# One transformer block: mixed token mixers, output projection and convolutional gated feed-forward

A Trainium2 kernel in Tile, and a series of changes to it. Each change is traced through the code, then its result is given.

Every large product goes through `group`, which streams weight chunks, splits them into float32r high and low parts and issues three matmuls per weight block into four PSUM tiles. Each `group` over eight chunks advances a block clock by 32 ticks, and `at` books attention, recurrence and normalisation work to be written at those ticks. The PE runs in code order under `tc.manual_schedule`, while the other engines are scheduled by readiness and priority. The first phase forms the mixer outputs; the second projects them, adds the residual, runs the feed-forward part and writes the output. Slots of tags such as `mm`, `pa`, `big`, `q1` and `f1` decide how far work may run ahead.

## The inputs

The reference program's inputs, by name, type and shape:

~~~text
x: float32 [1, 512, 2048]
norm_gains: float32 [1, 4, 2048]
w_in: float32 [1, 2048, 5632]
w_out: float32 [1, 2048, 2048]
rel_bias: float32 [32, 4]
diff_lambda: float32 [1, 4, 64]
diff_subln_g: float32 [1, 128]
lru_conv_w: float32 [1, 4, 512]
lru_conv_b: float32 [1, 512]
lru_w_gate: float32 [1, 2, 8, 64, 64]
lru_b_gate: float32 [1, 2, 512]
lru_lambda: float32 [1, 512]
sc_conv_w: float32 [1, 3, 512]
ffn_w_up: float32 [1, 2048, 8192]
ffn_conv_w: float32 [1, 3, 8192]
ffn_w_down: float32 [1, 4096, 2048]
~~~

## The kernel

This version passes the check below.

~~~python
from contextlib import ExitStack
import numpy as np
import concourse.bass as bass
import concourse.tile as tile
from concourse import mybir
from concourse._compat import with_exitstack
F32 = mybir.dt.float32
F32R = mybir.dt.float32r
AF = mybir.ActivationFunctionType
ALU = mybir.AluOpType
PSUM = bass.MemoryType.PSUM
DRAM = bass.MemoryType.DRAM
P = 128
S = 512
D = 2048
KT = D // P
FF = 2 * D
EPS = 1e-6
AHEAD = 1000000
ALL = slice(0, S)
HALVES = (slice(0, S // 2), slice(S // 2, S))
NEG = -1e30
LAM_INIT = 0.8 - 0.6
PC = {}
_n = 0
for _name, _w in (("g", 64), ("lru_w", 16), ("lru_b", 4), ("b_gate", 8), ("lam", 4), ("sc_w", 12),
                  ("ffn_w", 192), ("sub_g", 1), ("dl", 256), ("rel", 4)):
    PC[_name] = _n
    _n += _w
NPAR = _n
CI, CT, C1, CJ, CH = 0, 128, 256, 384, 512
NCON = CH + 640
KB = {0: (0, 512), 1: (512, 384), 3: (896, 128), 2: (1024, 256)}
BANKS = ((0, 512, (0,)), (512, 512, (1, 3)), (1024, 256, (2,)))
@with_exitstack
def trunk(ctx: ExitStack, tc: tile.TileContext, xT, params, consts, wgate, w_in, w_out, w_up, w_dn, out):
    nc = tc.nc
    V, A, G, T = nc.vector, nc.scalar, nc.gpsimd, nc.tensor
    ctx.enter_context(tc.manual_schedule(engines={mybir.EngineType.PE}))
    const = ctx.enter_context(tc.tile_pool(name="const", bufs=1))
    act = ctx.enter_context(tc.tile_pool(name="act", bufs=1))
    wp = ctx.enter_context(tc.tile_pool(name="wp", bufs=3))
    big = ctx.enter_context(tc.tile_pool(name="big", bufs=16))
    dram = ctx.enter_context(tc.tile_pool(name="dram", bufs=1, space=DRAM))
    mm = ctx.enter_context(tc.tile_pool(name="mm", bufs=4, space=PSUM))
    pa = ctx.enter_context(tc.tile_pool(name="pa", bufs=4, space=PSUM))
    def mm_tile():
        return mm.tile([P, S], F32, name="mm")
    def pa_tile():
        return pa.tile([P, S], F32, name="pa")
    par = const.tile([P, NPAR], F32, name="par")
    with tc.high_priority(offset=AHEAD):
        nc.sync.dma_start(out=par[:, 0:64], in_=params[:, 0:64])
    con = const.tile([P, CH], F32, name="con")
    eps = const.tile([P, 1], F32, name="eps")
    V.memset(eps, EPS)
    ident = con[:, CI:CI + P]
    ones = con[:, C1:C1 + P]
    flip = con[:, CJ:CJ + P]
    def pc(name, i=0):
        return par[:, PC[name] + i:PC[name] + i + 1]
    def gain(i, k):
        return pc("g", i * KT + k)
    A.preload_act_table_set("natural_log_exp_and_others")
    def chunk(src, pieces=1):
        with tc.high_priority(offset=AHEAD):
            raw = wp.tile([P, 2, S], F32, name="w_raw")
            hi = wp.tile([P, 2, S], F32R, name="w_hi")
            lo = wp.tile([P, 2, S], F32R, name="w_lo")
            for i in range(pieces):
                sl = slice(2 * i // pieces, 2 * (i + 1) // pieces)
                nc.sync.dma_start(out=raw[:, sl], in_=src[:, sl])
                A.copy(out=hi[:, sl], in_=raw[:, sl])
                V.tensor_tensor(out=lo[:, sl], in0=raw[:, sl], in1=hi[:, sl].bitcast(F32), op=ALU.subtract)
        return hi, lo
    beside = {}
    clock = [0]
    def at(block, fn):
        assert block >= clock[0], (block, clock[0])
        beside.setdefault(block, []).append(fn)
    def tick():
        clock[0] += 1
        for fn in beside.pop(clock[0], ()):
            fn()
    def flush():
        while beside:
            tick()
    def matmul3(ps, sh, sl, mh, ml, first, last):
        T.matmul(ps, lhsT=sh, rhs=mh, start=first, stop=False)
        T.matmul(ps, lhsT=sh, rhs=ml, start=False, stop=False)
        T.matmul(ps, lhsT=sl, rhs=mh, start=False, stop=last)
    def group(chunks, hi, lo, order, evac, pool_tile=mm_tile, ts=ALL, before=None, tokens_out=False):
        n = len(chunks)
        w = ts.stop - ts.start
        pss = [pool_tile()[:, 0:w] for _ in range(4)]
        for c in range(n):
            if before is not None:
                before(c)
            fine = before is not None and c == 0
            wh, wl = chunk(chunks[c], 2 if fine else 1)
            for u, kk in ([(u, kk) for kk in range(2) for u in range(4)] if fine else
                          [(u, kk) for u in range(4) for kk in range(2)]):
                us = slice(u * P, (u + 1) * P)
                k = order[2 * c + kk]
                first, last = c == 0 and kk == 0, c == n - 1 and kk == 1
                if tokens_out:
                    matmul3(pss[u], hi[k][:, us], lo[k][:, us], wh[:, kk], wl[:, kk], first, last)
                else:
                    matmul3(pss[u], wh[:, kk, us], wl[:, kk, us], hi[k][:, ts], lo[k][:, ts], first, last)
                if last:
                    with tc.high_priority(offset=AHEAD):
                        more = evac(u, pss[u])
                    if more is not None:
                        more()
                if kk == 1:
                    tick()
    def split(src, hi, lo, scale=None):
        if scale is None:
            A.copy(out=hi, in_=src)
            V.tensor_tensor(out=lo, in0=src, in1=hi.bitcast(F32), op=ALU.subtract)
        else:
            A.activation(out=hi, in_=src, func=AF.Copy, scale=scale)
            V.scalar_tensor_tensor(out=lo, in0=src, scalar=scale, in1=hi.bitcast(F32),
                                   op0=ALU.mult, op1=ALU.subtract)
    def rstd_of(ss, n, dst, tmp):
        w = dst.shape[-1]
        v = tmp()[:, 0:w]
        V.tensor_scalar(out=v, in0=ss, scalar1=1.0 / n, scalar2=EPS, op0=ALU.mult, op1=ALU.add)
        y = tmp()[:, 0:w]
        A.activation(out=y, in_=ss, func=AF.Ln, scale=1.0 / n, bias=eps)
        A.activation(out=y, in_=y, func=AF.Exp, scale=-0.5)
        V.tensor_tensor(out=v, in0=v, in1=y, op=ALU.mult)
        V.tensor_tensor(out=v, in0=v, in1=y, op=ALU.mult)
        V.tensor_scalar(out=v, in0=v, scalar1=-0.5, scalar2=1.5, op0=ALU.mult, op1=ALU.add)
        V.tensor_tensor(out=dst, in0=v, in1=y, op=ALU.mult)
    held_back = []
    def traced():
        return len(nc.cur_bb.bb.instructions)
    def after_act(mark):
        held_back[:] = [i for i in list(nc.cur_bb.bb.instructions)[mark:] if type(i).__name__ == "InstActivation"]
    def order_act(ins):
        for i in held_back:
            if i.name != ins.ins.name:
                tc.add_manual_dep(ins.ins, i.name, mybir.DependencyInfo(
                    mybir.DependencyClass.NoSync, mybir.DependencyReason.DATA), reason="table sets")
        return ins
    act_h = [act.tile([P, S], F32R, name=f"ah{k}") for k in range(KT)]
    act_l = [act.tile([P, S], F32R, name=f"al{k}") for k in range(KT)]
    natural = list(range(KT))
    y_d = [dram.tile([P, S], F32, name=f"y_d{k}") for k in range(KT)]
    x1_d = [dram.tile([P, 4, S], F32, name=f"x1_d{q}") for q in range(4)]
    f_d = dram.tile([4, 640], F32, name="f_d")
    with ExitStack() as ph:
        t2p = ph.enter_context(tc.tile_pool(name="t2p", bufs=8))
        t5p = ph.enter_context(tc.tile_pool(name="t5p", bufs=6))
        ph1 = ph.enter_context(tc.tile_pool(name="ph1", bufs=1))
        sm = ph.enter_context(tc.tile_pool(name="sm", bufs=4))
        def t2(dt=F32):
            return t2p.tile([P, S], dt, name="t2")
        def t515():
            return t2p.tile([P, 515], F32, name="t515", bufs=2)
        def t5(dt=F32):
            return t5p.tile([P, 1280], dt, name="t5")
        def big_tile(dt=F32):
            return big.tile([P, S], dt, name="big")
        ssum = ph1.tile([P, S], F32, name="ssum")
        def load_x(c):
            with tc.high_priority(offset=AHEAD):
                xr = t5()[:, 0:2 * S].rearrange("p (k t) -> p k t", k=2)
                if c > 0:
                    nc.sync.dma_start(out=xr, in_=xT[2 * c:2 * c + 2].rearrange("k p t -> p k t"))
                for kk in range(2):
                    k = 2 * c + kk
                    if c == 0:
                        nc.sync.dma_start(out=xr[:, kk], in_=xT[k])
                    split(xr[:, kk], act_h[k], act_l[k], gain(0, k))
                for kk in range(2):
                    sq = t2()
                    A.activation(out=sq, in_=xr[:, kk], func=AF.Square)
                    if c + kk == 0:
                        G.tensor_copy(out=ssum, in_=sq)
                    else:
                        G.tensor_tensor(out=ssum, in0=ssum, in1=sq, op=ALU.add)
        wg = ph1.tile([P, 8, P], F32, name="wg")
        tri_r = const.tile([P, P], F32R, name="tri_r")
        ones_r = const.tile([P, P], F32R, name="ones_r")
        rstd0 = ph1.tile([P, S], F32, name="rstd0")
        rstd0q = ph1.tile([P, S], F32, name="rstd0q")
        rcol = ph1.tile([P, 4], F32, name="rcol")
        def load_consts():
            nc.sync.dma_start(out=par[:, 64:NPAR], in_=params[:, 64:NPAR])
            nc.sync.dma_start(out=con, in_=consts[:, 0:CH])
            nc.sync.dma_start(out=wg, in_=wgate)
            A.copy(out=tri_r, in_=con[:, CT:CT + P])
            A.copy(out=ones_r, in_=ones)
        def norm0():
            ps = pa_tile()
            T.matmul(ps, lhsT=ones, rhs=ssum, start=True, stop=True)
            with tc.high_priority(offset=AHEAD):
                rstd_of(ps, D, rstd0, t2)
            V.tensor_scalar(out=rstd0q, in0=rstd0, scalar1=0.125, scalar2=0.0, op0=ALU.mult, op1=ALU.add)
        def norm0_columns():
            ps = pa_tile()
            for tb in range(4):
                T.matmul(ps[:, tb:tb + 1], lhsT=rstd0[:, tb * P:(tb + 1) * P], rhs=ident[:, 0:1],
                         start=True, stop=True)
            V.tensor_copy(out=rcol, in_=ps[:, 0:4])
        def first(c):
            for n in ((0, 1) if c == 0 else (c + 1,) if c < 7 else ()):
                load_x(n)
            if c == 2:
                load_consts()
        at(25, norm0)
        at(50, norm0_columns)
        def in_group(g, evac, order=natural, **kw):
            group([w_in[g, c] for c in range(8)], act_h, act_l, order, evac, **kw)
        def mul_rstd(dst, ps, r=None):
            V.tensor_tensor(out=dst, in0=ps, in1=rstd0 if r is None else r, op=ALU.mult)
        def store_y(k, y):
            nc.sync.dma_start(out=y_d[k], in_=y)
        def lru_group(pair, before=None):
            xs, gs = {}, {}
            def evac(u, ps):
                b = 2 * pair + u // 2
                if u % 2 == 0:
                    xs[b] = t515()
                    V.memset(xs[b][:, 0:3], 0.0)
                    mul_rstd(xs[b][:, 3:515], ps)
                else:
                    gs[b] = big_tile()
                    mul_rstd(gs[b], ps)
            in_group(pair, evac, before=before)
            return xs, gs
        lru0 = lru_group(0, first)
        negb = ph1.tile([P, 8], F32, name="negb")
        V.tensor_scalar(out=negb, in0=par[:, PC["b_gate"]:PC["b_gate"] + 8], scalar1=-1.0, scalar2=0.0,
                        op0=ALU.mult, op1=ALU.add)
        lam_ap = par[:, PC["lam"]:PC["lam"] + 4]
        sp8 = ph1.tile([P, 4], F32, name="sp8")
        nsp8 = ph1.tile([P, 4], F32, name="nsp8")
        la_e = ph1.tile([P, 4], F32, name="la_e")
        la_s = ph1.tile([P, 4], F32, name="la_s")
        la_q = ph1.tile([P, 4], F32, name="la_q")
        la_m = ph1.tile([P, 4], F32, name="la_m")
        V.scalar_tensor_tensor(out=la_e, in0=lam_ap, scalar=-1.0, in1=lam_ap, op0=ALU.mult, op1=ALU.max)
        A.activation(out=la_e, in_=la_e, func=AF.Exp, scale=-1.0)
        V.tensor_scalar(out=la_s, in0=la_e, scalar1=2.0, scalar2=0.0, op0=ALU.add, op1=ALU.add)
        V.reciprocal(out=la_s, in_=la_s)
        V.tensor_tensor(out=la_s, in0=la_s, in1=la_e, op=ALU.mult)
        V.tensor_tensor(out=la_q, in0=la_s, in1=la_s, op=ALU.mult)
        V.memset(la_m, 1.0 / 17)
        for n in (15, 13, 11, 9, 7, 5, 3, 1):
            V.tensor_tensor(out=la_m, in0=la_m, in1=la_q, op=ALU.mult)
            V.tensor_scalar(out=la_m, in0=la_m, scalar1=1.0 / n, scalar2=0.0, op0=ALU.add, op1=ALU.add)
        V.tensor_tensor(out=la_m, in0=la_m, in1=la_s, op=ALU.mult)
        V.tensor_scalar(out=la_e, in0=lam_ap, scalar1=-1.0, scalar2=0.0, op0=ALU.mult, op1=ALU.max)
        V.scalar_tensor_tensor(out=sp8, in0=la_m, scalar=2.0, in1=la_e, op0=ALU.mult, op1=ALU.add)
        V.tensor_scalar(out=sp8, in0=sp8, scalar1=8.0, scalar2=0.0, op0=ALU.mult, op1=ALU.add)
        V.tensor_scalar(out=nsp8, in0=sp8, scalar1=-1.0, scalar2=0.0, op0=ALU.mult, op1=ALU.add)
        lm = ph1.tile([P, 2], F32, name="lm")
        lmp = ph1.tile([P, 128], F32, name="lmp")
        dl = PC["dl"]
        for i in range(2):
            V.tensor_tensor(out=lmp[:, i * 64:(i + 1) * 64], in0=par[:, dl + 128 * i:dl + 128 * i + 64],
                            in1=par[:, dl + 128 * i + 64:dl + 128 * i + 128], op=ALU.mult)
            V.reduce_sum(out=lm[:, i:i + 1], in_=lmp[:, i * 64:(i + 1) * 64], axis=mybir.AxisListType.X)
        A.activation(out=lm, in_=lm, func=AF.Exp)
        lam = ph1.tile([P, 1], F32, name="lam")
        V.scalar_tensor_tensor(out=lam, in0=lm[:, 0:1], scalar=LAM_INIT, in1=lm[:, 1:2],
                               op0=ALU.add, op1=ALU.subtract)
        gsub = ph1.tile([P, 1], F32, name="gsub")
        V.tensor_scalar(out=gsub, in0=pc("sub_g"), scalar1=1.0 - LAM_INIT, scalar2=0.0,
                        op0=ALU.mult, op1=ALU.add)
        def lru(pair, xs, gs):
            t0 = clock[0]
            mark = traced()
            keep = {}
            blocks = (2 * pair, 2 * pair + 1)
            def conv():
                for b in blocks:
                    order_act(A.activation(out=gs[b], in_=gs[b], func=AF.Gelu_apprx_tanh))
                after_act(mark)
                for b in blocks:
                    xb = xs[b]
                    xc = t2()
                    V.tensor_scalar(out=xc, in0=xb[:, 0:512], scalar1=pc("lru_w", 4 * b), scalar2=pc("lru_b", b),
                                    op0=ALU.mult, op1=ALU.add)
                    for j in range(1, 4):
                        V.scalar_tensor_tensor(out=xc, in0=xb[:, j:j + 512], scalar=pc("lru_w", 4 * b + j), in1=xc,
                                               op0=ALU.mult, op1=ALU.add)
                    keep[b] = xc
            def gates(b):
                xc = keep[b]
                sig = []
                for gi in range(2):
                    ps = pa_tile()
                    T.matmul(ps, lhsT=wg[:, gi * 4 + b, :], rhs=xc, start=True, stop=True)
                    e = big_tile()
                    order_act(A.activation(out=e, in_=ps, func=AF.Exp, scale=-1.0,
                                           bias=negb[:, gi * 4 + b:gi * 4 + b + 1]))
                    V.tensor_scalar(out=e, in0=e, scalar1=1.0, scalar2=0.0, op0=ALU.add, op1=ALU.add)
                    V.reciprocal(out=e, in_=e)
                    sig.append(e)
                a = big_tile()
                A.activation(out=a, in_=sig[0], func=AF.Exp, scale=nsp8[:, b:b + 1])
                th = sig[0]
                A.activation(out=th, in_=sig[0], func=AF.Tanh, scale=sp8[:, b:b + 1])
                V.tensor_tensor(out=xc, in0=xc, in1=sig[1], op=ALU.mult)
                a2 = sig[1]
                V.tensor_tensor(out=a2, in0=a, in1=a, op=ALU.mult)
                V.scalar_tensor_tensor(out=a2, in0=a2, scalar=1.0, in1=th, op0=ALU.add, op1=ALU.mult)
                keep[b] = (a, a2, xc)
            def scan():
                after_act(mark)
                for b in blocks:
                    a, a2, xc = keep[b]
                    order_act(A.activation(out=a2, in_=a2, func=AF.Sqrt))
                    V.tensor_tensor(out=xc, in0=xc, in1=a2, op=ALU.mult)
                    V.tensor_tensor_scan(out=a, data0=a, data1=xc, initial=0.0, op0=ALU.mult, op1=ALU.add)
                    y = t2()
                    V.tensor_tensor(out=y, in0=a, in1=gs[b], op=ALU.mult)
                    store_y(8 + b, y)
                after_act(mark)
            at(t0 + 1, conv)
            at(t0 + 9, lambda: gates(blocks[0]))
            at(t0 + 13, lambda: gates(blocks[1]))
            at(t0 + 22, scan)
        lru(0, *lru0)
        lru(1, *lru_group(1))
        TT = [ph1.tile([P, S], F32, name=f"TT{h}") for h in range(4)]
        def bias_values():
            onehot = t5()[0:32, 0:640]
            nc.sync.dma_start(out=onehot, in_=consts[0:32, CH:CH + 640])
            fb = t5()[0:4, 0:640]
            for c0, cw in ((0, 512), (512, 128)):
                ps = pa_tile()
                T.matmul(ps[0:4, 0:cw], lhsT=par[0:32, PC["rel"]:PC["rel"] + 4], rhs=onehot[:, c0:c0 + cw],
                         start=True, stop=True)
                V.tensor_copy(out=fb[:, c0:c0 + cw], in_=ps[0:4, 0:cw])
            nc.sync.dma_start(out=f_d, in_=fb)
        at(clock[0] + 26, bias_values)
        def qk_group(g, dst):
            def evac(u, ps):
                t = big_tile()
                mul_rstd(t, ps, rstd0q if u % 2 == 0 else rstd0)
                dst.setdefault(u // 2, []).append(t)
            in_group(g, evac)
        def v_group(g, dst):
            def evac(u, ps):
                t = big_tile()
                A.activation(out=t, in_=ps, func=AF.Copy, scale=rcol[:, u:u + 1])
                dst.append(t)
            in_group(g, evac, tokens_out=True)
        def stick(t0, pr, e, q, k, vs):
            rows = slice(64 * e, 64 * e + 64)
            h = 2 * pr + e
            st = {}
            def mask(t, kb):
                off = KB[kb][0]
                G.affine_select(out=t[:, off:off + P], in_=t[:, off:off + P], pattern=[[1, P]],
                                compare_op=ALU.is_gt, fill=0.0, base=0, channel_multiplier=-1)
            def logits(bank):
                c0, cw, kbs = BANKS[bank]
                if not st:
                    for n in ("na", "sp", "ls"):
                        st[n] = t5()
                    st["sh"], st["sl"] = t5(F32R), t5(F32R)
                na, sp, ls, sh, sl = (st[n] for n in ("na", "sp", "ls", "sh", "sl"))
                z = pa_tile()
                for kb in kbs:
                    off, w = KB[kb]
                    T.matmul(z[:, off - c0:off - c0 + w], lhsT=k[rows, kb * P:(kb + 1) * P],
                             rhs=q[rows, kb * P:512], start=kb == kbs[0], stop=kb == kbs[-1])
                cs = slice(c0, c0 + cw)
                with tc.issue_after(pre[0].ins):
                    A.activation(out=na[:, cs], in_=z[:, 0:cw], func=AF.Abs)
                    A.activation(out=na[:, cs], in_=na[:, cs], func=AF.Exp, scale=-1.0)
                    A.activation(out=na[:, cs], in_=na[:, cs], func=AF.Ln, bias=1.0)
                V.scalar_tensor_tensor(out=sp[:, cs], in0=z[:, 0:cw], scalar=0.0, in1=na[:, cs],
                                       op0=ALU.max, op1=ALU.add)
                for kb in kbs:
                    mask(sp, kb)
                V.scalar_tensor_tensor(out=ls[:, cs], in0=z[:, 0:cw], scalar=0.0, in1=na[:, cs],
                                       op0=ALU.min, op1=ALU.subtract)
                A.copy(out=sh[:, cs], in_=sp[:, cs])
                V.tensor_tensor(out=sl[:, cs], in0=sp[:, cs], in1=sh[:, cs].bitcast(F32), op=ALU.subtract)
            def sums(bank):
                c0, cw, kbs = BANKS[bank]
                cum = pa_tile()
                todo = []
                for kb in kbs:
                    off, w = KB[kb]
                    for part in (st["sh"], st["sl"]):
                        todo.append((off - c0, w, tri_r, part[:, off:off + w]))
                        for k2 in range(kb + 1, 4):
                            o2, w2 = KB[k2]
                            todo.append((off - c0 + w - w2, w2, ones_r, part[:, o2:o2 + w2]))
                for n, (o0, w, stat, mv) in enumerate(todo):
                    T.matmul(cum[:, o0:o0 + w], lhsT=stat, rhs=mv, start=n == 0, stop=n == len(todo) - 1)
                ls = st["ls"][:, c0:c0 + cw]
                V.tensor_tensor(out=ls, in0=ls, in1=cum[:, 0:cw], op=ALU.subtract)
                with tc.issue_after(pre[0].ins):
                    A.activation(out=ls, in_=ls, func=AF.Exp)
                for kb in kbs:
                    mask(st["ls"], kb)
            def values():
                o = pa_tile()
                for kb in range(4):
                    off, w = KB[kb]
                    T.matmul(o[rows, kb * P:512], lhsT=vs[kb][:, 64 * h:64 * h + 64],
                             rhs=st["ls"][:, off:off + w], start=kb == 0, stop=kb == 3)
                if e == 0:
                    ys[pr] = t2()
                A.copy(out=ys[pr][rows], in_=o[rows])
                if e == 1:
                    store_y(pr, ys.pop(pr))
            for n, bank in enumerate((1, 2, 0)):
                at(t0 + n, lambda bank=bank: logits(bank))
            for n, bank in enumerate((2, 1, 0)):
                at(t0 + 7 + n, lambda bank=bank: sums(bank))
            at(t0 + 13, values)
        pre = []
        def preload():
            pre.append(order_act(A.preload_act_table_set("natural_log_exp_and_others")))
        at(clock[0] + 26, preload)
        ys, vs = {}, []
        v_group(2, vs)
        t0 = 0
        for g, prs in ((3, (0, 1)), (4, (2, 3))):
            qk = {}
            qk_group(g, qk)
            t0 = max(t0, clock[0] + 2)
            for i, pr in enumerate(prs):
                for e in range(2):
                    stick(t0, pr, e, qk[i][0], qk[i][1], vs)
                    t0 += 12
        hks = {}
        def bias_load(h):
            hks[h] = t2()
            fv = f_d[h:h + 1, 0:1]
            nc.sync.dma_start(out=hks[h], in_=bass.AP(fv.tensor, fv.offset, [[1, P], [1, S]]))
        def bias_flip(h):
            ps = pa_tile()
            T.matmul(ps, lhsT=flip, rhs=hks.pop(h), start=True, stop=True)
            V.tensor_copy(out=TT[h], in_=ps)
            V.memset(TT[h][0:64, 448:512], NEG)
        def diff(t0, h, q, k, vd):
            st = {}
            def probs(i):
                w = P * (i + 1)
                p, rs = [], []
                for m in range(2):
                    rows = slice(64 * m, 64 * m + 64)
                    lg = pa_tile()
                    T.matmul(lg[:, 0:w], lhsT=q[rows, i * P:(i + 1) * P], rhs=k[rows, 0:w], start=True, stop=True)
                    pt = t2()
                    mx = sm.tile([P, 4], F32, name="mx")
                    V.tensor_tensor_reduce(out=pt[:, 0:w], in0=lg[:, 0:w], in1=TT[h][:, 512 - w:512], scale=1.0,
                                           scalar=-3.0e38, op0=ALU.add, op1=ALU.max, accum_out=mx[:, 0:1])
                    V.tensor_scalar(out=mx[:, 1:2], in0=mx[:, 0:1], scalar1=-1.0, scalar2=0.0,
                                    op0=ALU.mult, op1=ALU.add)
                    with tc.issue_after(pre[0].ins):
                        A.activation(out=pt[:, 0:w], in_=pt[:, 0:w], func=AF.Exp, bias=mx[:, 1:2],
                                     accum_out=mx[:, 2:3])
                    V.reciprocal(out=mx[:, 3:4], in_=mx[:, 2:3])
                    p.append(pt)
                    rs.append(mx)
                V.tensor_tensor(out=rs[1][:, 3:4], in0=rs[1][:, 3:4], in1=lam, op=ALU.mult)
                V.tensor_scalar(out=p[1][:, 0:w], in0=p[1][:, 0:w], scalar1=rs[1][:, 3:4], scalar2=0.0,
                                op0=ALU.mult, op1=ALU.add)
                V.scalar_tensor_tensor(out=p[0][:, 0:w], in0=p[0][:, 0:w], scalar=rs[0][:, 3:4], in1=p[1][:, 0:w],
                                       op0=ALU.mult, op1=ALU.subtract)
                st["p", i] = p[0]
            def flips(i):
                w = P * (i + 1)
                ps = pa_tile()
                for kb in range(i + 1):
                    T.transpose(out=ps[:, kb * P:(kb + 1) * P], in_=st["p", i][:, kb * P:(kb + 1) * P], identity=ident)
                st["at", i] = t2()
                A.copy(out=st["at", i][:, 0:w], in_=ps[:, 0:w])
            def values(i):
                if i == 0:
                    st["o"] = pa_tile()
                for kb in range(i + 1):
                    T.matmul(st["o"][:, i * P:(i + 1) * P], lhsT=vd[kb][:, h * P:(h + 1) * P],
                             rhs=st["at", i][:, kb * P:(kb + 1) * P], start=kb == 0, stop=kb == i)
                if i == 3:
                    st["ot"], st["sq"] = t2(), t2()
                    A.copy(out=st["ot"], in_=st["o"])
                    A.activation(out=st["sq"], in_=st["o"], func=AF.Square)
            def norm():
                ps = pa_tile()
                T.matmul(ps, lhsT=ones, rhs=st["sq"], start=True, stop=True)
                with tc.issue_after(pre[0].ins):
                    rstd_of(ps, P, st["sq"], t2)
                V.scalar_tensor_tensor(out=st["ot"], in0=st["ot"], scalar=gsub, in1=st["sq"],
                                       op0=ALU.mult, op1=ALU.mult)
                store_y(4 + h, st["ot"])
            for i in range(4):
                at(t0 + 7 * i, lambda i=i: probs(i))
                at(t0 + 7 * i + 8, lambda i=i: flips(i))
                at(t0 + 7 * i + 12, lambda i=i: values(i))
            at(t0 + 36, norm)
        for h in range(4):
            at(clock[0] + 4 + 2 * h, lambda h=h: bias_load(h))
            at(clock[0] + 14 + 2 * h, lambda h=h: bias_flip(h))
        vd = []
        v_group(5, vd)
        for g, hs in ((6, (0, 1)), (7, (2, 3))):
            qk = {}
            qk_group(g, qk)
            t0 = max(t0, clock[0] + 2)
            for i, h in enumerate(hs):
                diff(t0, h, qk[i][0], qk[i][1], vd)
                t0 += 28
        sc, y_sc = {}, {}
        def sc_done(b):
            cb, xb, bb = sc[("c", b)], sc[("x", b)], sc[("b", b)]
            V.tensor_tensor(out=cb[:, 3:515], in0=cb[:, 3:515], in1=xb, op=ALU.mult)
            t = t2()
            V.tensor_scalar(out=t, in0=cb[:, 1:513], scalar1=pc("sc_w", 3 * b), scalar2=0.0,
                            op0=ALU.mult, op1=ALU.add)
            for j in (1, 2):
                V.scalar_tensor_tensor(out=t, in0=cb[:, 1 + j:513 + j], scalar=pc("sc_w", 3 * b + j), in1=t,
                                       op0=ALU.mult, op1=ALU.add)
            V.tensor_tensor(out=bb, in0=t, in1=bb, op=ALU.mult)
            y_sc[12 + b] = bb
        for gi, units in enumerate(SC_ORDER):
            def evac(u, ps, units=units):
                kind, b = units[u]
                if kind == "c":
                    t = t515()
                    V.memset(t[:, 0:3], 0.0)
                    mul_rstd(t[:, 3:515], ps)
                else:
                    t = big_tile()
                    mul_rstd(t, ps)
                sc[(kind, b)] = t
            in_group(8 + gi, evac, Y_ORDER if gi == 2 else natural)
            done = [b for b in range(4) if all((kd, b) in sc for kd in "cxb")]
            for b in done:
                sc_done(b)
                for kd in "cxb":
                    sc.pop((kd, b))
        assert not beside
        with tc.high_priority(offset=AHEAD):
            for k in Y_ORDER:
                if k in y_sc:
                    yr = y_sc[k]
                elif k % 2 == 0:
                    pair = t5()
                    for kk in range(2):
                        nc.sync.dma_start(out=pair[:, kk * S:(kk + 1) * S], in_=y_d[k + kk])
                    yr = pair[:, 0:S]
                else:
                    yr = pair[:, S:2 * S]
                split(yr, act_h[k], act_l[k])
    with ExitStack() as ph:
        t2p = ph.enter_context(tc.tile_pool(name="t2f", bufs=8))
        ffp = ph.enter_context(tc.tile_pool(name="ffp", bufs=2))
        ph2 = ph.enter_context(tc.tile_pool(name="ph2", bufs=1))
        def t2(dt=F32):
            return t2p.tile([P, S], dt, name="f2")
        def t1(dt=F32):
            return t2p.tile([P, S // 2], dt, name="f1", bufs=3)
        class SumSq:
            def __init__(self, tag="q2", bufs=4, direct=1):
                self.n, self.tag, self.bufs, self.direct, self.last = 0, tag, bufs, direct, []
                self.acc = ph2.tile([P, S // 2], F32, name="ss", bufs=4)
            def add(self, src):
                sq = t2p.tile([P, S // 2], F32, name=self.tag, bufs=self.bufs)
                A.activation(out=sq, in_=src, func=AF.Square)
                if self.n == 0:
                    self.first = sq
                elif self.n < KT - self.direct:
                    G.tensor_tensor(out=self.acc, in0=self.first if self.n == 1 else self.acc, in1=sq, op=ALU.add)
                else:
                    self.last.append(sq)
                self.n += 1
                return self.n == KT
            def rstd(self, dst):
                ps = pa_tile()[:, 0:S // 2]
                terms = [self.acc] + self.last
                for n, t in enumerate(terms):
                    T.matmul(ps, lhsT=ones, rhs=t, start=n == 0, stop=n == len(terms) - 1)
                with tc.high_priority(offset=AHEAD):
                    rstd_of(ps, D, dst, t1)
        rstd1 = ph2.tile([P, S], F32, name="rstd1")
        rstd2 = ph2.tile([P, S], F32, name="rstd2")
        rstd3 = ph2.tile([P, S], F32, name="rstd3")
        ss1 = [SumSq("q1", 4), SumSq("q1", 4)]
        mg = {}
        xs = [ffp.tile([P, 4, S], F32, name="gh" if q % 2 == 0 else "gl") for q in range(4)]
        for q in range(4):
            nc.sync.dma_start(out=xs[q], in_=xT[4 * q:4 * q + 4].rearrange("k p t -> p k t"))
        def residual(hf):
            ts = HALVES[hf]
            ss1[hf].rstd(rstd1[:, ts])
            ss2 = SumSq()
            for k in range(KT):
                x1 = xs[k // 4][:, k % 4, ts]
                m = mg[k][:, ts]
                V.tensor_tensor(out=m, in0=m, in1=rstd1[:, ts], op=ALU.mult)
                V.tensor_tensor(out=x1, in0=x1, in1=m, op=ALU.add)
                split(x1, act_h[k][:, ts], act_l[k][:, ts], gain(2, k))
            for k in range(KT):
                ss2.add(xs[k // 4][:, k % 4, ts])
            at(clock[0] + 72, lambda: ss2.rstd(rstd2[:, ts]))
            if hf == 1:
                for q in range(4):
                    nc.sync.dma_start(out=x1_d[q], in_=xs[q])
        def out_group(g, hfs, ts, pool_tile):
            def evac(u, ps):
                k = 4 * g + u
                if k not in mg:
                    mg[k] = big.tile([P, S], F32, name="big")
                A.activation(out=mg[k][:, ts], in_=ps, func=AF.Copy, scale=gain(1, k))
                for hf in hfs:
                    if ss1[hf].add(ps if len(hfs) == 1 else ps[:, HALVES[hf]]):
                        at(clock[0] + 4, lambda: residual(hf))
            group([w_out[g, c] for c in range(8)], act_h, act_l, Y_ORDER, evac, pool_tile, ts)
        for g in range(2):
            out_group(g, (0, 1), ALL, mm_tile)
        for hf in range(2):
            for g in range(2, 4):
                out_group(g, (hf,), HALVES[hf], mm_tile if g == 2 else pa_tile)
        NJ = FF // S
        Gs = {}
        def up(j):
            ub, conv = {}, {}
            def evac(half, u, ps, ts):
                if ts.start == 0:
                    ub[half, u] = ffp.tile([P, 514], F32, name="ub", bufs=8)
                    V.memset(ub[half, u][:, 0:2], 0.0)
                t = ub[half, u]
                V.tensor_tensor(out=t[:, 2 + ts.start:2 + ts.stop], in0=ps, in1=rstd2[:, ts], op=ALU.mult)
                return (lambda: conv_glu(half, u)) if ts.stop == S else None
            def conv_glu(half, u):
                t = ub[half, u]
                ch = 3 * (half * 32 + 4 * j + u)
                y = t2()
                V.tensor_scalar(out=y, in0=t[:, 0:512], scalar1=pc("ffn_w", ch), scalar2=0.0,
                                op0=ALU.mult, op1=ALU.add)
                for i in (1, 2):
                    V.scalar_tensor_tensor(out=y, in0=t[:, i:i + 512], scalar=pc("ffn_w", ch + i), in1=y,
                                           op0=ALU.mult, op1=ALU.add)
                if half == 0:
                    mark = traced()
                    A.activation(out=y, in_=y, func=AF.Gelu_apprx_tanh)
                    after_act(mark)
                    conv[u] = y
                else:
                    V.tensor_tensor(out=y, in0=y, in1=conv[u], op=ALU.mult)
                    split(y, gh[:, u], gl[:, u])
            gh = ffp.tile([P, 4, S], F32R, name="gh")
            gl = ffp.tile([P, 4, S], F32R, name="gl")
            for ts in (HALVES if j == 0 else (ALL,)):
                for half in range(2):
                    group([w_up[8 * half + j, c] for c in range(8)], act_h, act_l, natural,
                          lambda u, ps, half=half, ts=ts: evac(half, u, ps, ts),
                          mm_tile if half == 0 else pa_tile, ts)
            Gs[j] = ([gh[:, i] for i in range(4)], [gl[:, i] for i in range(4)])
        acc = [None] * KT
        ss3 = [SumSq(), SumSq("q1", 4, 4)]
        def down_group(j, g, ts, hf=None):
            def evac(u, ps):
                k = 4 * g + u
                if j == 0:
                    acc[k] = big.tile([P, S], F32, name="big")
                    A.copy(out=acc[k], in_=ps)
                else:
                    V.tensor_tensor(out=acc[k][:, ts], in0=acc[k][:, ts], in1=ps, op=ALU.add)
                return (lambda: squares(hf, k)) if hf is not None else None
            def squares(hf, k):
                if ss3[hf].add(acc[k][:, ts]):
                    at(clock[0] + 4, lambda: finish(hf))
            gh, gl = Gs[j]
            group([w_dn[j, g, c] for c in range(2)], gh, gl, [0, 1, 2, 3], evac,
                  mm_tile if g % 2 == 0 else pa_tile, ts)
        def finish(hf):
            ts = HALVES[hf]
            ss3[hf].rstd(rstd3[:, ts])
            for k in range(KT):
                if k % 2 == 0:
                    o = t2().rearrange("p (k t) -> p k t", k=2)
                t = acc[k][:, ts]
                V.scalar_tensor_tensor(out=t, in0=t, scalar=gain(3, k), in1=rstd3[:, ts],
                                       op0=ALU.mult, op1=ALU.mult)
                (G if hf == 1 and k % 8 < 5 else V).tensor_tensor(out=o[:, k % 2], in0=t, in1=x1s[k][:, ts],
                                                                  op=ALU.add)
                if k % 2 == 1:
                    nc.sync.dma_start(out=out[hf, k // 2], in_=o)
        up(0)
        for j in range(NJ - 1):
            up(j + 1)
            for g in range(4):
                down_group(j, g, ALL)
        x1s = [act.tile([P, S], F32, name=f"ah{k}") for k in range(KT)]
        for k in range(KT):
            nc.sync.dma_start(out=x1s[k], in_=x1_d[k // 4][:, k % 4])
        order_act(A.preload_act_table_set("natural_log_exp_and_others"))
        for hf in range(2):
            for g in range(4):
                down_group(NJ - 1, g, HALVES[hf], hf)
        flush()
Y_ORDER = [8, 9, 10, 11, 0, 1, 2, 3, 4, 5, 6, 7, 12, 13, 14, 15]
SC_ORDER = (
    (("c", 0), ("x", 0), ("b", 0), ("c", 1)),
    (("x", 1), ("b", 1), ("c", 2), ("x", 2)),
    (("b", 2), ("c", 3), ("x", 3), ("b", 3)),
)
def _buckets():
    starts = [(-1200, 15), (-90, 14), (-63, 13), (-45, 12), (-31, 11), (-22, 10), (-15, 9), (-11, 8)]
    starts += [(-i, i) for i in range(7, 0, -1)] + [(0, 0)] + [(i, 16 + i) for i in range(1, 8)]
    starts += [(8, 24), (12, 25), (16, 26), (23, 27), (32, 28), (46, 29), (64, 30), (91, 31)]
    rel = np.arange(-511, 129)
    out = np.zeros(rel.shape, np.int64)
    for first, b in starts:
        out[rel >= first] = b
    return out
def _constants():
    c = np.zeros((P, NCON), np.float32)
    i = np.arange(P)
    c[i, CI + i] = 1.0
    c[:, CT:CT + P] = i[:, None] > i[None, :]
    c[:, C1:C1 + P] = 1.0
    c[i, CJ + P - 1 - i] = 1.0
    b = _buckets()
    c[b, CH + np.arange(640)] = 1.0
    return c
def _chunks(w, groups):
    k, n = w.shape
    w4 = w.reshape(k // 256, 2, P, n // P, P)
    return np.ascontiguousarray(
        np.stack([w4[:, :, :, list(g), :].transpose(0, 2, 1, 3, 4).reshape(k // 256, P, 2, 512) for g in groups]))
def _layout(x, norm_gains, w_in, w_out, rel_bias, diff_lambda, diff_subln_g, lru_conv_w, lru_conv_b,
            lru_w_gate, lru_b_gate, lru_lambda, sc_conv_w, ffn_w_up, ffn_conv_w, ffn_w_down):
    cols = lambda a: np.asarray(a).reshape(-1, P).T
    par = np.zeros((P, NPAR), np.float32)
    def put(name, a):
        par[:a.shape[0], PC[name]:PC[name] + a.shape[1]] = a
    put("g", np.concatenate([cols(norm_gains[0, i]) for i in range(4)], axis=1))
    taps = lambda w: w.T.reshape(-1, P, w.shape[0]).transpose(1, 0, 2).reshape(P, -1)
    put("lru_w", taps(lru_conv_w[0]))
    put("lru_b", cols(lru_conv_b[0]))
    put("b_gate", np.concatenate([cols(lru_b_gate[0, i]) for i in range(2)], axis=1))
    put("lam", cols(lru_lambda[0]))
    put("sc_w", taps(sc_conv_w[0]))
    put("ffn_w", taps(ffn_conv_w[0]))
    put("sub_g", diff_subln_g[0].reshape(P, 1))
    put("dl", np.broadcast_to(diff_lambda[0].reshape(1, 256), (P, 256)))
    put("rel", rel_bias)
    wg = np.zeros((P, 8, P), np.float32)
    for g in range(2):
        for n in range(8):
            r = 64 * (n % 2)
            wg[r:r + 64, g * 4 + n // 2, r:r + 64] = lru_w_gate[0, g, n]
    B = {n: 4 * i for i, n in enumerate(("sq", "sk", "sv", "dq", "dk", "dv", "lx", "lg", "b", "c", "x"))}
    two = lambda p, q, i: (B[p] + i, B[q] + i, B[p] + i + 1, B[q] + i + 1)
    four = lambda p: tuple(B[p] + i for i in range(4))
    groups = [two("lx", "lg", 0), two("lx", "lg", 2), four("sv"), two("sq", "sk", 0), two("sq", "sk", 2),
              four("dv"), two("dq", "dk", 0), two("dq", "dk", 2)]
    groups += [tuple(B[kd] + b for kd, b in u) for u in SC_ORDER]
    win = _chunks(w_in[0], groups)
    y_pairs = [k // 2 for k in Y_ORDER[::2]]
    win[10] = win[10][y_pairs]
    nat = lambda n: [tuple(range(4 * i, 4 * i + 4)) for i in range(n)]
    dn = _chunks(ffn_w_down[0], nat(4))
    return {
        "xT": np.ascontiguousarray(x[0].T).reshape(KT, P, S),
        "params": par,
        "consts": _constants(),
        "wgate": wg,
        "w_in": win,
        "w_out": np.ascontiguousarray(_chunks(w_out[0], nat(4))[:, y_pairs]),
        "w_up": _chunks(ffn_w_up[0], nat(16)),
        "w_dn": np.ascontiguousarray(dn.reshape(4, 8, 2, P, 2, 512).transpose(1, 0, 2, 3, 4, 5)),
    }
def kernel(**inputs):
    import concourse.bacc as bacc
    from concourse.bass_utils import run_bass_kernel_spmd
    named = _layout(**{k: np.asarray(v) for k, v in inputs.items()})
    nc = bacc.Bacc("TRN2", target_bir_lowering=False, num_devices=1, dynamic_dma_scratch_size=1024)
    arrays, args = {}, []
    for name, a in named.items():
        arrays[f"in_{name}_dram"] = a
        args.append(nc.dram_tensor(f"in_{name}_dram", a.shape, mybir.dt.from_np(a.dtype), kind="ExternalInput").ap())
    args.append(nc.dram_tensor("out_0_dram", (2, KT // 2, P, 2, S // 2), F32, kind="ExternalOutput").ap())
    with tile.TileContext(nc) as tc:
        trunk(tc, *args)
    r = run_bass_kernel_spmd(nc, [arrays], core_ids=[0])
    got = r.results[0]["out_0_dram"]
    return np.ascontiguousarray(got.transpose(0, 4, 1, 3, 2)).reshape(1, S, D)
~~~

## The check

Each version is built for the chip and then run in the instruction-level simulator with its race detector on. The run must end, and the outputs must be finite and agree with the reference within bounds. A version can fail by a data race (a PSUM bank conflict among them), a semaphore race, a deadlock, NaN or inf, wrong values, a read of memory that it has not written, or a refusal by the build. The simulator fills memory that was never written with NaN and refuses most reads of bytes that still belong to an earlier tile. Tile gives a tile its slot at its first write; tiles of one tag take their slots in the order in which the code first writes them, while other ready work may be reordered; a deadlock over slots is found when the kernel is built.

## Change 1, to the kernel above

~~~diff
--- before.py
+++ after.py
@@ -339,19 +339,47 @@
                 V.tensor_copy(out=fb[:, c0:c0 + cw], in_=ps[0:4, 0:cw])
             nc.sync.dma_start(out=f_d, in_=fb)
         at(clock[0] + 26, bias_values)
+        LOW, HIGH = slice(0, 64), slice(64, 128)
+        class Scores:
+            def query(self, ps):
+                f = t2()
+                mul_rstd(f, ps, rstd0q)
+                return lambda: self.split_query(f)
+            def split_query(self, f):
+                self.qs = [big_tile(F32R) for _ in range(2)]
+                for t, own, other in zip(self.qs, (LOW, HIGH), (HIGH, LOW)):
+                    A.copy(out=t[own], in_=f[own])
+                    V.tensor_tensor(out=t[other], in0=f[own], in1=t[own].bitcast(F32), op=ALU.subtract)
+            def key(self, ps):
+                f = t2()
+                mul_rstd(f, ps)
+                return lambda: self.split_key(f)
+            def split_key(self, f):
+                self.kh = [big_tile(F32R) for _ in range(2)]
+                self.kl = big_tile(F32R)
+                for t, own, other in zip(self.kh, (LOW, HIGH), (HIGH, LOW)):
+                    A.copy(out=t[own], in_=f[own])
+                    A.copy(out=t[other], in_=f[own])
+                    V.tensor_tensor(out=self.kl[own], in0=f[own], in1=t[own].bitcast(F32), op=ALU.subtract)
+            def transposed(self, z, e, ks, ts, first, last):
+                own = (LOW, HIGH)[e]
+                T.matmul(z, lhsT=self.kh[e][:, ks], rhs=self.qs[e][:, ts], start=first, stop=False)
+                T.matmul(z, lhsT=self.kl[own, ks], rhs=self.qs[e][own, ts], start=False, stop=last)
+            def straight(self, z, e, ts, ks):
+                own = (LOW, HIGH)[e]
+                T.matmul(z, lhsT=self.qs[e][:, ts], rhs=self.kh[e][:, ks], start=True, stop=False)
+                T.matmul(z, lhsT=self.qs[e][own, ts], rhs=self.kl[own, ks], start=False, stop=True)
         def qk_group(g, dst):
             def evac(u, ps):
-                t = big_tile()
-                mul_rstd(t, ps, rstd0q if u % 2 == 0 else rstd0)
-                dst.setdefault(u // 2, []).append(t)
+                return (dst[u // 2].query if u % 2 == 0 else dst[u // 2].key)(ps)
             in_group(g, evac)
         def v_group(g, dst):
             def evac(u, ps):
-                t = big_tile()
+                t = ph1.tile([P, S], F32, name="v", bufs=4)
                 A.activation(out=t, in_=ps, func=AF.Copy, scale=rcol[:, u:u + 1])
                 dst.append(t)
             in_group(g, evac, tokens_out=True)
-        def stick(t0, pr, e, q, k, vs):
+        def stick(t0, pr, e, qk, vs):
             rows = slice(64 * e, 64 * e + 64)
             h = 2 * pr + e
             st = {}
@@ -369,8 +397,8 @@
                 z = pa_tile()
                 for kb in kbs:
                     off, w = KB[kb]
-                    T.matmul(z[:, off - c0:off - c0 + w], lhsT=k[rows, kb * P:(kb + 1) * P],
-                             rhs=q[rows, kb * P:512], start=kb == kbs[0], stop=kb == kbs[-1])
+                    qk.transposed(z[:, off - c0:off - c0 + w], e, slice(kb * P, (kb + 1) * P), slice(kb * P, 512),
+                                  kb == kbs[0], kb == kbs[-1])
                 cs = slice(c0, c0 + cw)
                 with tc.issue_after(pre[0].ins):
                     A.activation(out=na[:, cs], in_=z[:, 0:cw], func=AF.Abs)
@@ -427,12 +455,12 @@
         v_group(2, vs)
         t0 = 0
         for g, prs in ((3, (0, 1)), (4, (2, 3))):
-            qk = {}
+            qk = (Scores(), Scores())
             qk_group(g, qk)
             t0 = max(t0, clock[0] + 2)
             for i, pr in enumerate(prs):
                 for e in range(2):
-                    stick(t0, pr, e, qk[i][0], qk[i][1], vs)
+                    stick(t0, pr, e, qk[i], vs)
                     t0 += 12
         hks = {}
         def bias_load(h):
@@ -444,15 +472,14 @@
             T.matmul(ps, lhsT=flip, rhs=hks.pop(h), start=True, stop=True)
             V.tensor_copy(out=TT[h], in_=ps)
             V.memset(TT[h][0:64, 448:512], NEG)
-        def diff(t0, h, q, k, vd):
+        def diff(t0, h, qk, vd):
             st = {}
             def probs(i):
                 w = P * (i + 1)
                 p, rs = [], []
                 for m in range(2):
-                    rows = slice(64 * m, 64 * m + 64)
                     lg = pa_tile()
-                    T.matmul(lg[:, 0:w], lhsT=q[rows, i * P:(i + 1) * P], rhs=k[rows, 0:w], start=True, stop=True)
+                    qk.straight(lg[:, 0:w], m, slice(i * P, (i + 1) * P), slice(0, w))
                     pt = t2()
                     mx = sm.tile([P, 4], F32, name="mx")
                     V.tensor_tensor_reduce(out=pt[:, 0:w], in0=lg[:, 0:w], in1=TT[h][:, 512 - w:512], scale=1.0,
@@ -507,11 +534,11 @@
         vd = []
         v_group(5, vd)
         for g, hs in ((6, (0, 1)), (7, (2, 3))):
-            qk = {}
+            qk = (Scores(), Scores())
             qk_group(g, qk)
             t0 = max(t0, clock[0] + 2)
             for i, h in enumerate(hs):
-                diff(t0, h, qk[i][0], qk[i][1], vd)
+                diff(t0, h, qk[i], vd)
                 t0 += 28
         sc, y_sc = {}, {}
         def sc_done(b):
~~~

The change splits each query and key into float32r high and low parts laid out by partition halves, and moves the `v_group` outputs from `big` to a four-slot tag `v`. Two things are to be checked: whether every slot that `vd` takes in `v` is released by `vs` readers without waiting on later PE work, and whether the `Scores` tiles live together fit `big`'s sixteen slots.

`v_group(2, vs)` fills all four `v` slots, and `values` reads every `vs[kb]` once per head. A group takes 32 ticks, so group 3 ends at 128 and the eight `stick` calls start at 130, 142 and so on to 214. The last `values` is booked at 227. `v_group(5, vd)` covers 160 to 192 and group 6 covers 192 to 224.

At 192 the first matmul of group 6 needs an `mm` slot. All four hold the sums of `v_group(5, vd)`, which only `A.activation(out=t, in_=ps, func=AF.Copy, scale=rcol[:, u:u + 1])` reads. Its `t` needs a `v` slot, and four of four belong to `vs` until the PE reaches 227. The PE runs in code order, so it cannot reach 227 while it waits at 192. The circle is closed.

In `big`, one `Scores` holds 2 + 2 + 1 = 5 tiles. Near 160 pair 0 has had its last reader at 144, and near 256 head 0 at 247, so 5 + 10 = 15 of 16 slots are live. That place holds; the `v` slots deadlock.

Verdict: it deadlocks.

Result: the version deadlocked.

~~~text
DeadlockException: Deadlock detected!
Tile t515_4222 (needed by I-4223, InstMemset from kernel.py::560) is waiting for a slot of tag 't515' (without tag= or offset=, a tile's tag is its name) of pool 't2p' (bufs=2); all of that tag's slots are held by t515_3766, t515_3799.
Tile v_2432 (needed by I-2433, InstActivation from kernel.py::379) is waiting for a slot of tag 'v' (without tag= or offset=, a tile's tag is its name) of pool 'ph1' (bufs=4); all of that tag's slots are held by v_1194, v_1202, v_1210, v_1218.
Tile mm_2506 (needed by I-2516, InstMatmult from kernel.py::89) is waiting for a slot of tag 'mm' (without tag= or offset=, a tile's tag is its name) of pool 'mm' (bufs=4); all of that tag's slots are held by mm_1987, mm_1988, mm_1989, mm_1990.
[cut]
~~~

## Change 2, to the kernel above

~~~diff
--- before.py
+++ after.py
@@ -562,9 +562,9 @@
         def t2(dt=F32):
             return t2p.tile([P, S], dt, name="f2")
         def t1(dt=F32):
-            return t2p.tile([P, S // 2], dt, name="f1", bufs=3)
+            return t2p.tile([P, S // 2], dt, name="f1", bufs=6)
         class SumSq:
-            def __init__(self, tag="q2", bufs=4, direct=1):
+            def __init__(self, tag="f1", bufs=6, direct=1):
                 self.n, self.tag, self.bufs, self.direct, self.last = 0, tag, bufs, direct, []
                 self.acc = ph2.tile([P, S // 2], F32, name="ss", bufs=4)
             def add(self, src):
~~~

The change gives `SumSq`'s default squares the tag `f1`, now six slots, which they share with the `v` and `y` temporaries of `rstd_of`. Two things are to be checked: whether six `f1` slots cover the squares both `ss2` objects keep in `last` plus those temporaries, and whether first writes in `f1` can follow code order when `rstd_of` runs at high priority.

`f1` receives, in code order, `v` and `y` of `ss1[0].rstd`, sixteen squares of the first `ss2`, `v` and `y` of `ss1[1].rstd`, sixteen squares of the second `ss2`, then one pair from each `ss2`'s own `rstd`. The squares of `ss3[0]`, with one kept, and the pairs that `finish` makes come later. The second `residual` comes 64 ticks after the first, so `at(clock[0] + 72, lambda: ss2.rstd(rstd2[:, ts]))` puts the first `ss2.rstd` eight ticks behind it. Fifteen squares per object are freed by `G.tensor_tensor`; one stays in `last`. Two kept squares plus `v` and `y` make four of six slots. In bytes, `f1` grows by 3 KiB and `q2`'s 4 KiB go.

High priority picks among ready instructions and leaves a tag's first writes in code order, so the first `ss2`'s `v` stands behind the second's squares. Those squares need `rstd1[:, ts]`, from matmuls eight ticks earlier on the PE, and slots freed by GpSimd adds. None of them needs that `v` or PE work behind it, so no wait turns back on itself.

Verdict: it passes the check.

Result: the version passed the check.

## Change 3, on top of change 2

~~~diff
--- before.py
+++ after.py
@@ -583,12 +583,11 @@
                 terms = [self.acc] + self.last
                 for n, t in enumerate(terms):
                     T.matmul(ps, lhsT=ones, rhs=t, start=n == 0, stop=n == len(terms) - 1)
-                with tc.high_priority(offset=AHEAD):
-                    rstd_of(ps, D, dst, t1)
+                rstd_of(ps, D, dst, t1)
         rstd1 = ph2.tile([P, S], F32, name="rstd1")
         rstd2 = ph2.tile([P, S], F32, name="rstd2")
         rstd3 = ph2.tile([P, S], F32, name="rstd3")
-        ss1 = [SumSq("q1", 4), SumSq("q1", 4)]
+        ss1 = [SumSq("q1", 5), SumSq("q1", 5)]
         mg = {}
         xs = [ffp.tile([P, 4, S], F32, name="gh" if q % 2 == 0 else "gl") for q in range(4)]
         for q in range(4):
@@ -623,7 +622,7 @@
             out_group(g, (0, 1), ALL, mm_tile)
         for hf in range(2):
             for g in range(2, 4):
-                out_group(g, (hf,), HALVES[hf], mm_tile if g == 2 else pa_tile)
+                out_group(g, (hf,), HALVES[hf], mm_tile)
         NJ = FF // S
         Gs = {}
         def up(j):
@@ -661,7 +660,7 @@
                           mm_tile if half == 0 else pa_tile, ts)
             Gs[j] = ([gh[:, i] for i in range(4)], [gl[:, i] for i in range(4)])
         acc = [None] * KT
-        ss3 = [SumSq(), SumSq("q1", 4, 4)]
+        ss3 = [SumSq(), SumSq("q1", 5, 4)]
         def down_group(j, g, ts, hf=None):
             def evac(u, ps):
                 k = 4 * g + u
~~~

The change drops the high priority around `rstd_of` in `SumSq.rstd`, gives `q1` five slots, and makes every `out_group` use `mm_tile`. Two things are to be checked: whether each `out_group` frees its four `mm` slots, `Square` reads included, without needing later PE work, and whether `q1`'s five slots cover the squares `ss1` and `ss3[1]` hold until their `rstd` matmuls.

Each `out_group` holds four `mm` tiles for 32 ticks. Their readers are the Copy into `mg[k]` and `A.activation(out=sq, in_=src, func=AF.Square)`. `mg` takes 16 tiles from the 16 slots of `big`, and every reader of earlier `big` tiles stands before this phase in the code. A square's slot is released by a `G.tensor_tensor` add, except the sixteenth, kept in `last` until the matmul in `rstd`. For the next group to get its `mm` slots, that square must only be written, into a free slot. `residual` comes three ticks into the next group, and nothing before it waits for it.

`q1` is asked for with 5 by both `ss1` objects and by `ss3[1]`. In the first two groups, two `first` squares and one new square per object make four. Later one kept `last` stands beside circulating squares. `ss1[1].last` is read in its `residual`, before `ss3[1]` begins; `ss3[1]` keeps its last four squares, four of five. The dropped priority adds no dependence.

Verdict: it passes the check.

Result: the version passed the check.

## Change 4, on top of change 3

~~~diff
--- before.py
+++ after.py
@@ -562,9 +562,9 @@
         def t2(dt=F32):
             return t2p.tile([P, S], dt, name="f2")
         def t1(dt=F32):
-            return t2p.tile([P, S // 2], dt, name="f1", bufs=6)
+            return t2p.tile([P, S // 2], dt, name="f1", bufs=10)
         class SumSq:
-            def __init__(self, tag="f1", bufs=6, direct=1):
+            def __init__(self, tag="f1", bufs=10, direct=1):
                 self.n, self.tag, self.bufs, self.direct, self.last = 0, tag, bufs, direct, []
                 self.acc = ph2.tile([P, S // 2], F32, name="ss", bufs=4)
             def add(self, src):
@@ -587,7 +587,7 @@
         rstd1 = ph2.tile([P, S], F32, name="rstd1")
         rstd2 = ph2.tile([P, S], F32, name="rstd2")
         rstd3 = ph2.tile([P, S], F32, name="rstd3")
-        ss1 = [SumSq("q1", 5), SumSq("q1", 5)]
+        ss1 = [SumSq("q1", 6), SumSq("q1", 6)]
         mg = {}
         xs = [ffp.tile([P, 4, S], F32, name="gh" if q % 2 == 0 else "gl") for q in range(4)]
         for q in range(4):
@@ -629,7 +629,7 @@
             ub, conv = {}, {}
             def evac(half, u, ps, ts):
                 if ts.start == 0:
-                    ub[half, u] = ffp.tile([P, 514], F32, name="ub", bufs=8)
+                    ub[half, u] = ffp.tile([P, 514], F32, name="ub", bufs=5)
                     V.memset(ub[half, u][:, 0:2], 0.0)
                 t = ub[half, u]
                 V.tensor_tensor(out=t[:, 2 + ts.start:2 + ts.stop], in0=ps, in1=rstd2[:, ts], op=ALU.mult)
@@ -660,7 +660,7 @@
                           mm_tile if half == 0 else pa_tile, ts)
             Gs[j] = ([gh[:, i] for i in range(4)], [gl[:, i] for i in range(4)])
         acc = [None] * KT
-        ss3 = [SumSq(), SumSq("q1", 5, 4)]
+        ss3 = [SumSq(), SumSq("q1", 6, 4)]
         def down_group(j, g, ts, hf=None):
             def evac(u, ps):
                 k = 4 * g + u
@@ -681,7 +681,7 @@
             ss3[hf].rstd(rstd3[:, ts])
             for k in range(KT):
                 if k % 2 == 0:
-                    o = t2().rearrange("p (k t) -> p k t", k=2)
+                    o = t2p.tile([P, 2, S // 2], F32, name="fin", bufs=4)
                 t = acc[k][:, ts]
                 V.scalar_tensor_tensor(out=t, in0=t, scalar=gain(3, k), in1=rstd3[:, ts],
                                        op0=ALU.mult, op1=ALU.mult)
~~~

The change resizes tags in the second phase: `f1` to ten slots, `q1` to six, `ub` to five, and a new four-slot tag `fin` for the output tiles in `finish`. Two things are to be checked: whether all pools open in that phase fit one SBUF partition, and whether `up(0)`, which writes eight `ub` tiles before the second half's pass, can proceed with five slots.

`f2` has 8 slots of 2 KiB, `f1` 10 of 1 KiB, `q1` 6 of 1 KiB and `fin` 4 of 2 KiB, so `t2f` takes 40 KiB per partition. `ffp` takes 2 × 8 KiB for `gh`, as much for `gl`, and 5 × 2056 bytes for `ub`: 42 KiB. The outer pools stay open: `const` 5.2, `act` 64, `wp` 36 and `big` 32, together 137.2 KiB. The Trainium skill's "SBUF — State Buffer" gives 224 KiB per partition, so under 4.8 KiB remain even before the DMA scratch. `ph2`, opened last, needs three `rstd` tiles of 2 KiB and four `ss` slots of 1 KiB, 10 KiB in all.

In `up(0)` four `ub[0, u]` stay live while `ub[1, 0]` takes the fifth slot, and its evacuation frees one `pa` tile. The second `ss2.rstd` uses that `pa` slot, after which half 0's second pass, on `mm`, completes and releases `ub[0, u]`. Five slots can proceed. The build stops at `ph2`, which does not fit.

Verdict: the build refuses it.

Result: the version was refused by the build.

~~~text
ValueError: Not enough space for pool "ph2" with 10 kb per partition, max_allocated=0 in MemoryType.SB. There was 3.4375 kb per partition left
  Pool allocated at kernel.py:561
  line 789, in kernel: trunk(tc, *args)
~~~

## Change 5, to the kernel above

~~~diff
--- before.py
+++ after.py
@@ -630,13 +630,12 @@
             ub, conv = {}, {}
             def evac(half, u, ps, ts):
                 if ts.start == 0:
-                    ub[half, u] = ffp.tile([P, 514], F32, name="ub", bufs=8)
+                    ub[half, u] = ffp.tile([P, 514], F32, name="ub", bufs=5)
                     V.memset(ub[half, u][:, 0:2], 0.0)
                 t = ub[half, u]
                 V.tensor_tensor(out=t[:, 2 + ts.start:2 + ts.stop], in0=ps, in1=rstd2[:, ts], op=ALU.mult)
-                return (lambda: conv_glu(half, u)) if ts.stop == S else None
-            def conv_glu(half, u):
-                t = ub[half, u]
+                if ts.stop < S:
+                    return
                 ch = 3 * (half * 32 + 4 * j + u)
                 y = t2()
                 V.tensor_scalar(out=y, in0=t[:, 0:512], scalar1=pc("ffn_w", ch), scalar2=0.0,
@@ -645,9 +644,7 @@
                     V.scalar_tensor_tensor(out=y, in0=t[:, i:i + 512], scalar=pc("ffn_w", ch + i), in1=y,
                                            op0=ALU.mult, op1=ALU.add)
                 if half == 0:
-                    mark = traced()
                     A.activation(out=y, in_=y, func=AF.Gelu_apprx_tanh)
-                    after_act(mark)
                     conv[u] = y
                 else:
                     V.tensor_tensor(out=y, in0=y, in1=conv[u], op=ALU.mult)
~~~

The change cuts `ub` to five slots, moves the `conv_glu` work into the high-priority `evac`, and drops the `after_act` call after the Gelu. Two things are to be checked: whether `up(0)`, which begins eight `ub` tiles before its second half's pass, can release slots in time, and whether each activation gets its table set when `held_back` no longer tracks the Gelus before the last preload.

In `up(0)` the pass over `HALVES[0]` writes four `ub[0, u]` from `mm` tiles, then four `ub[1, u]` from `pa` tiles, and `if ts.stop < S:` returns before any convolution. `ub[1, 0]` takes the fifth slot and its multiply frees one `pa` slot; the other three `pa` tiles wait. The PE goes on to half 0's second pass, on the `mm` slots that `ub[0, u]` emptied. Eleven ticks in, the second `ss2.rstd` takes the free `pa` slot and yields the second half of `rstd2`. The evacuation then convolves `ub[0, u]` and releases four slots for `ub[1, 1]` to `ub[1, 3]`, which frees `pa` for the last pass.

`held_back` now keeps the recurrence's activations, so the final `order_act` no longer puts the preload behind the last Gelu. The edges are `NoSync` ordering only. The Trainium skill's "ScalarE: Activation LUTs" says that a compiler pass puts a load before every activation that needs one. A Gelu behind the preload costs another load, not a wrong value.

Verdict: it passes the check.

Result: the version passed the check.

## Change 6, to the kernel above

~~~diff
--- before.py
+++ after.py
@@ -572,23 +572,21 @@
                 A.activation(out=sq, in_=src, func=AF.Square)
                 if self.n == 0:
                     self.first = sq
-                elif self.n < KT - self.direct:
+                elif self.n < KT - 1:
                     G.tensor_tensor(out=self.acc, in0=self.first if self.n == 1 else self.acc, in1=sq, op=ALU.add)
                 else:
-                    self.last.append(sq)
+                    self.last = sq
                 self.n += 1
                 return self.n == KT
             def rstd(self, dst):
                 ps = pa_tile()[:, 0:S // 2]
-                terms = [self.acc] + self.last
-                for n, t in enumerate(terms):
-                    T.matmul(ps, lhsT=ones, rhs=t, start=n == 0, stop=n == len(terms) - 1)
-                with tc.high_priority(offset=AHEAD):
-                    rstd_of(ps, D, dst, t1)
+                T.matmul(ps, lhsT=ones, rhs=self.acc, start=True, stop=False)
+                T.matmul(ps, lhsT=ones, rhs=self.last, start=False, stop=True)
+                rstd_of(ps, D, dst, t1)
         rstd1 = ph2.tile([P, S], F32, name="rstd1")
         rstd2 = ph2.tile([P, S], F32, name="rstd2")
         rstd3 = ph2.tile([P, S], F32, name="rstd3")
-        ss1 = [SumSq("q1", 4), SumSq("q1", 4)]
+        ss1 = [SumSq(), SumSq()]
         mg = {}
         xs = [ffp.tile([P, 4, S], F32, name="gh" if q % 2 == 0 else "gl") for q in range(4)]
         for q in range(4):
~~~

The change makes `SumSq` keep a single `last` square, removes the high priority around `rstd_of`, and moves both `ss1` objects to the default tag `q2`. Two things are to be checked: whether `q2`'s four slots serve the interleaved squares of `ss1` and `ss2` in code order without a circular wait, and whether `acc` and `last` cover all `KT` squares for `ss3[1]`, still built with `direct=4`.

`q2` now serves `ss1`, `ss2` and `ss3[0]`. `residual(0)` is written three ticks into the group after the one that completes `ss1[0]`. In code order the first `ss2`'s sixteen squares therefore precede the last eight of `ss1[1]`, whose evacuations end the next two groups. Those sixteen wait for `ss1[0].rstd`, whose matmuls stand on the PE before those evacuations, and its `pa` slot comes from the previous group. Fifteen squares of each object circulate through `G.tensor_tensor`. The kept ones are `ss1[0].last` until its matmuls, then `ss2.last` beside `ss1[1].last`: two of four. The second `ss2` starts only after `ss1[1].last` has been read, so three slots serve it. No wait points at later PE work.

In `add`, square 0 becomes `first`, square 1 forms `acc` from it, and `elif self.n < KT - 1:` adds squares 2 to 14. Square 15 is `last`. The two matmuls of `rstd` read `acc` and `last`, so all 16 are summed. `direct=4` is stored and read by no line, so `ss3[1]` sums all its squares too.

Verdict: it passes the check.

Result: the version passed the check.

## Change 7, on top of change 3

~~~diff
--- before.py
+++ after.py
@@ -556,7 +556,7 @@
                     yr = pair[:, S:2 * S]
                 split(yr, act_h[k], act_l[k])
     with ExitStack() as ph:
-        t2p = ph.enter_context(tc.tile_pool(name="t2f", bufs=8))
+        t2p = ph.enter_context(tc.tile_pool(name="t2f", bufs=10))
         ffp = ph.enter_context(tc.tile_pool(name="ffp", bufs=2))
         ph2 = ph.enter_context(tc.tile_pool(name="ph2", bufs=1))
         def t2(dt=F32):
~~~

The change raises the default slot count of pool `t2f` from eight to ten, which applies to tag `f2`. Two things are to be checked: whether the ten `f2` slots fit one SBUF partition beside `act`, `wp`, `big`, `ffp`, `ph2` and the other `t2f` tags, and whether the `f2` tiles of `conv_glu` and `finish` rotate without overwriting a `conv[u]` still to be read.

The pool default of 10 applies to `f2`, the one `t2f` tag without its own `bufs`. `f2` is 10 × 2 KiB, `f1` 6 × 1 KiB and `q1` 5 × 1 KiB, so `t2f` takes 31 KiB per partition. `ffp` takes 32 KiB for `gh` and `gl` plus 8 × 2056 bytes for `ub`, 48 KiB. The pools of the outer stack stay open: `const` 5.2, `act` 64, `wp` 36 and `big` 32, together 137.2 KiB. By the Trainium skill's "SBUF — State Buffer" a partition has 224 KiB. That leaves less than 8 KiB, and the DMA scratch comes off it. `ph2` is opened last and needs `rstd1`, `rstd2` and `rstd3` at 2 KiB each and four `ss` slots of 1 KiB, 10 KiB in all.

The rotation is in order. Four `conv[u]` tiles stay live until the other half's multiply reads them, and that half writes four more `y`, so eight slots already cover them. A slot is given on only after its last reader. The space decides: `ph2` cannot be placed.

Verdict: the build refuses it.

Result: the version was refused by the build.

~~~text
ValueError: Not enough space for pool "ph2" with 10 kb per partition, max_allocated=0 in MemoryType.SB. There was 6.34375 kb per partition left
  Pool allocated at kernel.py:561
  line 789, in kernel: trunk(tc, *args)
~~~
